# A change to a kernel

A Trainium2 kernel in raw Bass. Each change is traced through the code before it is run; then its result is given, and at the end why.

## The inputs

From the reference program:

~~~python
D_MODEL = 1024
BATCH = 1
SEQ = 256
DEPTH = 2
GRID_W = 64
CTX_LEN = 256
N_MIXERS = 2
N_SSD_LAYERS = (DEPTH + 1) // 2
N_ATTN_LAYERS = DEPTH // 2
EPS = 1e-6
SSD_EXPAND = 2
D_INNER = SSD_EXPAND * D_MODEL
SSD_HEAD_DIM = 64
SSD_HEADS = D_INNER // SSD_HEAD_DIM
SSD_GROUPS = 4
SSD_HEADS_PER_GROUP = SSD_HEADS // SSD_GROUPS
D_STATE = 128
CONV_W = 5
CHUNK = 128
D_CONV_CH = D_INNER + 2 * SSD_GROUPS * D_STATE
D_IN_PROJ = 2 * D_INNER + 2 * SSD_GROUPS * D_STATE + 2 * SSD_HEADS
DA_HEADS = D_MODEL // 128
DA_HEAD_DIM = 64
DA_V_DIM = 2 * DA_HEAD_DIM
DA_QKV = 3 * DA_HEADS * 2 * DA_HEAD_DIM
Q_BLOCK = 128
ROPE_THETA = 10000.0
ROPE_PAIRS_PER_AXIS = DA_HEAD_DIM // 4
D_FF = -(-8 * D_MODEL // (3 * 256)) * 256
kernel_name = "hybrid_ssd_diffattn_dit_prefix"
~~~

The reference program's inputs, by name, type and shape:

~~~text
x: float32 [1, 256, 1024]
c: float32 [1, 1024]
ctx: float32 [1, 256, 1024]
c_ctx: float32 [1024]
w_ada: float32 [2, 1024, 6144]
b_ada: float32 [2, 6144]
norm1_w: float32 [2, 1024]
norm2_w: float32 [2, 1024]
ssd_w_in: float32 [1, 1024, 5184]
ssd_conv_w: float32 [1, 5, 3072]
ssd_conv_b: float32 [1, 3072]
ssd_a_log: float32 [1, 2, 32]
ssd_dt_bias: float32 [1, 2, 32]
ssd_d: float32 [1, 32]
ssd_norm_w: float32 [1, 2048]
ssd_w_out: float32 [1, 2048, 1024]
da_w_qkv: float32 [1, 1024, 3072]
da_w_o: float32 [1, 1024, 1024]
da_lq1: float32 [1, 64]
da_lk1: float32 [1, 64]
da_lq2: float32 [1, 64]
da_lk2: float32 [1, 64]
da_subln_w: float32 [1, 128]
ffn_w_gate: float32 [2, 1024, 2816]
ffn_w_up: float32 [2, 1024, 2816]
ffn_w_down: float32 [2, 2816, 1024]
final_norm_w: float32 [1024]
~~~

## The kernel

This version passes the check below. Parts that the changes do not touch are left out, as marked.

~~~python
import math
from contextlib import ExitStack
import numpy as np
import concourse.bass as bass
from concourse import mybir
F32 = mybir.dt.float32
F16 = mybir.dt.float16
BF16 = mybir.dt.bfloat16
ALU = mybir.AluOpType
ACT = mybir.ActivationFunctionType
AXX = mybir.AxisListType.X
P = 128
D = 1024
KC = D // P
TC = 256
T = 2 * TC
DI = 2048
NG = 4
# ... lines 19 to 21 left out
QT = DI // NG // P
NCH = T // P
FF = 2816
FC = FF // P
UN = 256
UF = KC * UN
EPS = 1e-6
WS = 64.0
AS = 16.0
# ... lines 31 to 43 left out
K_ID, K_ONE, K_PERM, K_COS, K_SIN, K_SUM, NKEEP = 0, 128, 256, 384, 640, 896, 898
S_TF, S_TB, S_NF, S_NB, NSTAGE = 0, 128, 256, 384, 512
U_SSD0 = 0
U_ZF = 3
U_GRP = U_ZF + 2
U_TAIL = U_GRP + 4 * (NG - 1)
# ... lines 50 to 68 left out
    def __init__(self, base, per=0, i=None):
        self.base, self.per, self.i = base, per, i
        self.slot = base % 2
    def plus(self, k):
        return Unit(self.base + k, self.per, self.i)
# ... lines 74 to 82 left out
def build(nc, cols, keep, stage, xT, wada, wadaT, crow, wdt, wxg, wz, wout, wgu, wdn, wv, wqk, wo, out):
    ctx = ExitStack()
    with ctx:
        def sb(name, shape, dt=F32):
            return ctx.enter_context(nc.sbuf_tensor(name, shape, dt))
        def sem(name):
            return ctx.enter_context(nc.semaphore(name))
# ... lines 90 to 106 left out
        small = sb("small", [P, 64])
        sq = sb("sq", [P, 2, T])
# ... lines 109 to 111 left out
        at = [0]
        def carve(n):
            a = at[0]
            at[0] += n
            assert at[0] <= AR, at[0]
            return arena[:, a:a + n]
        nt = carve(2 * T).rearrange("p (b t) -> p b t", b=2)
        n32 = carve(2 * T).rearrange("p (b t) -> p b t", b=2)
        rdg = carve(T)
# ... lines 121 to 126 left out
        at[0] = mark
# ... lines 128 to 136 left out
        G = carve(16 * T).rearrange("p (q t) -> p q t", q=16)
        pre = carve(2 * 520).rearrange("p (b s t) -> p b s t", b=2, s=2)
        xbc = carve(6 * T).rearrange("p (q t) -> p q t", q=6)
        xD = carve(QT * T).rearrange("p (q t) -> p q t", q=QT)
# ... lines 141 to 148 left out
        dg = carve(4)
        adh = carve(128).bitcast(F16)
# ... lines 151 to 157 stand in the diff
        AROWS = 96
        LDT, DST, DOUT, NEGA, DCH = range(5)
        def by_group(a):
            return a.rearrange("p (a c h) -> p c a h", a=2 * NG, c=NCH)
# ... lines 162 to 171 left out
        at[0] = gb + 8192
        abuf = carve(2 * UF).rearrange("p (b m k) -> p b m k", b=2, m=2)
        adump = carve(4 * D // 2).bitcast(BF16).rearrange("p (a k) -> p a k", a=4)
        at[0] = mark
# ... lines 176 to 179 left out
        at[0] = mark
# ... lines 181 to 202 left out
        ident, ones, perm = kp[:, K_ID:K_ID + P], kp[:, K_ONE:K_ONE + P], kp[:, K_PERM:K_PERM + P]
# ... lines 204 to 207 left out
        def cc(name, a=0, b=None):
            lo, hi = COL[name]
            return col[:, lo + a:(hi if b is None else lo + b)]
        bank = [ctx.enter_context(nc.psum_tensor(f"bank{i}", [P, 512], F32)) for i in range(8)]
        GB = bank[0:4]
        DB = bank[2:4]
        YB, OB, AB = bank[4], bank[5:7], bank[7]
# ... lines 215 to 237 left out
        c_ss, c_rt, c_rr, c_dg, c_bc = [sem(n) for n in ("c_ss", "c_rt", "c_rr", "c_dg", "c_bc")]
        nt_ok, n32_ok, hh_ok, h_ok = sem("nt_ok"), sem("n32_ok"), sem("hh_ok"), sem("h_ok")
# ... lines 240 to 245 stand in the diff
        prg_ok, xD_ok, xdd_ok, hm_ok, bt_ok = [sem(n) for n in ("prg_ok", "xD_ok", "xdd_ok", "hm_ok", "bt_ok")]
        d_mm, e_ok, t_ok, yd = sem("d_mm"), sem("e_ok"), sem("t_ok"), sem("yd")
        yb_ok, y_ok = sem("yb_ok"), sem("y_ok")
        a_mm, a_free = sem("a_mm"), sem("a_free")
        g_ok, gl_ok, gz_ok, gsq = sem("g_ok"), sem("gl_ok"), sem("gz_ok"), sem("gsq")
        gn_t, gn_h, gn_ok = sem("gn_t"), sem("gn_h"), sem("gn_ok")
        sg_ok, a32_ok, ah_ok, al_ok = sem("sg_ok"), sem("a32_ok"), sem("ah_ok"), sem("al_ok")
        v_mmd, v_ok, qk_ok, rot_mm, rope, qkr_ok, lam = [sem(n) for n in ("v_mmd", "v_ok", "qk_ok", "rot_mm", "rope", "qkr_ok", "lam")]
        s_mm, mx_ok, nb_ok, ea_ok, rs_ok, w_t, w_ok = [sem(n) for n in ("s_mm", "mx_ok", "nb_ok", "ea_ok", "rs_ok", "w_t", "w_ok")]
        wt_mm, wt_ok, pv_mm, os_ok = sem("wt_mm"), sem("wt_ok"), sem("pv_mm"), sem("os_ok")
# ... lines 256 to 259 left out
        O_PER = 9
        O_B, O_CB = (0, 0), (1, 0)
# ... lines 262 to 266 left out
        A_PER = 5
        A_ADA = 0
        A_YT = [1, 2, 3, 4]
        SQ_G = KC
        SQ_X = [0, None, SQ_G + 16, SQ_G + 18 + KC, SQ_G + 20 + 2 * KC, SQ_G + 20 + 3 * KC]
        XU = [0, None, 0, KC + 2, 2 * KC + 4, 3 * KC + 4]
        N2, N3, N4, N5 = (2, 3), (4, 5), 6, 7
        HN = {0: 0, 2: 1, 3: 2, 4: 3, 5: 4, 6: 5}
        HALF = [(0, TC), (TC, T)]
# ... lines 276 to 278 left out
        def pre_tile(tile):
            return px[:, tile - 2] if 2 <= tile < 5 else pre[:, tile % 2]
# ... lines 281 to 334 left out
        def _(act):
# ... lines 336 to 342 left out
            def cvt(u, n=UF):
                cvt_half(u, 0, 0, n // 2, 1)
                cvt_half(u, 1, n // 2, n)
# ... lines 346 to 363 left out
            def h_part(n, h, between):
                t0, t1 = HALF[h]
                at = HN[n] * KC
                for k in range(KC):
# ... lines 368 to 370 left out
                    act.activation(n32[:, k % 2, t0:t1], nt[:, k % 2, t0:t1], ACT.Identity, scale=wsc[:, k, h:h + 1],
                                   bias=wsh[:, k, h:h + 1]).then_inc(n32_ok, 1)
# ... lines 373 to 390 left out
            def evac_pre(u, g, tile, b):
                act.wait_ge(unit_done, u.half + (UD + 2))
                if tile == 0:
                    act.wait_ge(conv_ok, g * 6 + 2)
                if tile == 5:
# ... lines 396 to 401 stand in the diff
                    act.activation(zp[:, 2 * k + m, :], banks[m][:, :], ACT.Silu, scale=1.0 / (WS * AS)).then_inc(zp_ok, 1)
            def silu_xbc(g, tile):
# ... lines 404 to 410 stand in the diff
                act.wait_ge(d_mm, n + 1)
                act.wait_ge(yd, g * 8 + (2 * c + hq + 1))
                for h in range(4):
                    i = act.activation(E[:, hq, d, h, :], DB[q % 2][:, h * P:(h + 1) * P], ACT.Exp, scale=1.0 / DS,
                                       bias=PRg[:, NEGA, 2 * c + d, 4 * hq + h:4 * hq + h + 1])
                i.then_inc(e_ok, 1)
            def z_out(u):
                act.wait_ge(unit_done, u.half + (UD + 2))
                for m in range(2):
                    act.activation(zs[:, m, :], GB[m][:, :], ACT.Silu, scale=1.0 / (WS * AS)).then_inc(zs_ok, 1)
            def square_z(p):
                for m in range(2):
                    act.wait_ge(ssd, SQ_G + 2 * p + m - 1)
                    act.activation(sq[:, m, :], G[:, SQ_ORDER[p][m], :], ACT.Square).then_inc(sqd, 1)
            def ada_parts(g):
                act.wait_ge(ap_mm, g * 2 + 3)
# ... lines 427 to 432 stand in the diff
                act.activation(cb.rearrange("p c l -> p (c l)"), OB[1][:, :], ACT.Copy).then_inc(o_free[1], 1)
# ... lines 434 to 440 stand in the diff
                    act.activation(Hs[:, k, :], OB[k][:, :], ACT.Copy).then_inc(o_free[k], 1)
            def group(g, u):
# ... lines 443 to 468 stand in the diff
                silu_xbc(g + 1, 4)
                act.wait_ge(g_ok, g * 2 + 1)
                z_out(u.plus(3))
                silu_xbc(g + 1, 5)
            def last_group(g, u):
                prepare(g, u)
                exps(g, 0, 2)
# ... lines 476 to 504 left out
                act.activation(sqB, G[:, 12:16, TC:TC + P], ACT.Square).then_inc(gsq, 1)
                act.wait_ge(crow_in, 16)
                act.activation(araw[:, :], araw[:, :], ACT.Silu).then_inc(srow_ok, 1)
                z_out(u.plus(2))
                act.wait_ge(gz_ok, 3)
                act.activation(sqC, G[:, 12:16, TC + P:T], ACT.Square).then_inc(gsq, 1)
                act.wait_ge(gl_ok, 6)
                square_z(7)
# ... lines 513 to 519 stand in the diff
            act.wait_ge(s2z_ok, 1)
            act.activation(s2w[:, :, 0:2], cc("cvec").rearrange("p (k b) -> p k b", b=2), ACT.Silu).then_inc(s2_ok, 1)
# ... lines 522 to 564 left out
            cvt(Unit(U_SSD0 + 1))
            act.wait_ge(in_stage, 16)
            act.activation(masks[:, 0:2, :], stg[:, S_TF:S_TF + 256].rearrange("p (a l) -> p a l", a=2), ACT.Copy).then_inc(masks_ok, 1)
            act.activation(negm[:, :, :], stg[:, S_NF:S_NF + 256].rearrange("p (a l) -> p a l", a=2), ACT.Copy).then_inc(masks_ok, 1)
            u = Unit(U_SSD0)
# ... lines 570 to 575 stand in the diff
            act.wait_ge(dta, 1)
            act.activation(de, de, ACT.Exp, scale=-1.0).then_inc(dta, 1)
            act.activation(da, cc("alog"), ACT.Exp).then_inc(dta, 1)
# ... lines 579 to 584 stand in the diff
            act.activation(ldt, ldt, ACT.Ln).then_inc(ln_ok, 1)
# ... lines 586 to 591 stand in the diff
                act.activation(AT[0:AROWS, d, :], (YB, AB)[d][0:AROWS, :], ACT.Copy).then_inc(at_hi, 1)
            act.wait_ge(A_mm, 1)
            act.activation(PR[:, DOUT].rearrange("p c h -> p (c h)"), OB[1][:, 0:256], ACT.Exp, scale=1.0 / DS).then_inc(aexp, 1)
            act.activation(PR[:, DCH].rearrange("p c h -> p (c h)"), OB[1][:, 256:512], ACT.Exp, scale=1.0 / DS).then_inc(aexp, 1)
# ... lines 596 to 660 left out
            def v_out(b, m):
# ... lines 662 to 665 left out
                act.activation(v[:, 2 * m:2 * m + 2, b * UN:(b + 1) * UN], GB[m][:, :].rearrange("p (c f) -> p c f", c=2), ACT.Copy,
                               scale=1.0 / (WS * AS)).then_inc(v_ok, 1)
# ... lines 668 to 774 left out
        def _(ve):
# ... lines 776 to 784 left out
            def cvt(u, n=UF):
                cvt_half(u, 0, 0, n // 2)
                cvt_half(u, 1, n // 2, n)
# ... lines 788 to 793 left out
            def ada_out(g):
                ve.wait_ge(a_mm, g * A_PER + (A_ADA + 3))
                at_ = bass.ds(g * 4 + 2 * ADA_FIRST, 4)
                ve.tensor_tensor(adaf[:, at_, :], AB[:, 0:8].rearrange("p (c b) -> p c b", b=2),
                                 cc("bada")[:, at_][:, :, None].to_broadcast([P, 4, 2]), ALU.add).then_inc(a_free, 1)
# ... lines 799 to 828 left out
            def h_part(n, h, between):
                t0, t1 = HALF[h]
                at = HN[n] * KC
# ... lines 832 to 894 left out
            def columns0(p):
                ks = slice(2 * p, 2 * p + 2)
# ... lines 897 to 908 left out
            for k in range(1, KC, 2):
                columns0(k // 2)
                for b, a, e in [(0, 0, TC), (1, TC, T)]:
                    i = ve.tensor_scalar(nx[:, k, a:e], nx[:, k, a:e], wsc[:, k, b:b + 1], wsh[:, k, b:b + 1], ALU.mult, ALU.add)
                i.then_inc(n0_dve, 1)
                lo0(k - 1)
                lo0(k)
            cvt(Unit(U_SSD0 + 1))
# ... lines 917 to 934 stand in the diff
                ve.tensor_tensor(pick[rows, 4:32], pick[rows, 4:32], ident[rows, 32 * part:32 * part + 28], ALU.subtract).then_inc(step_ok, 1)
            ve.wait_ge(dt_mm, 1)
            db = cc("dtb")
            ve.scalar_tensor_tensor(dx.rearrange("p (c h) -> p c h", c=NCH), OB[0][:, 0:256].rearrange("p (c h) -> p c h", c=NCH),
                                    1.0 / (WS * AS), db[:, None, :].to_broadcast([P, NCH, 64]), ALU.mult, ALU.add).then_inc(dtv, 1)
            conv_tile(0, 0)
            cvt(Unit(U_SSD0 + 2))
# ... lines 942 to 956 left out
            step(ve.tensor_tensor(dr.rearrange("p (c h) -> p c h", c=NCH), dtf.rearrange("p (c h) -> p c h", c=NCH),
                                  da[:, None, :].to_broadcast([P, NCH, 64]), ALU.mult))
            drv = dr.rearrange("p (c a h) -> p c a h", c=NCH, a=2 * NG)
# ... lines 960 to 962 left out
                return b[:, :].rearrange("p (h f) -> p h f", h=HG)
# ... lines 964 to 969 stand in the diff
                ve.wait_ge(a_mm, g * A_PER + (A_YT[c] + 3))
                ve.tensor_tensor(G[:, bass.ds(g * QT, QT), c * P:(c + 1) * P], AB[:, :].rearrange("p (q l) -> p q l", q=QT),
                                 xD[:, :, c * P:(c + 1) * P], ALU.add).then_inc(a_free, 1)
            def from_chunk(g, c):
                ve.wait_ge(yd, g * 8 + (2 * c + 4))
                ve.wait_ge(a_free, g * A_PER + (A_YT[c] + 2))
                gs = G[:, bass.ds(g * QT, QT), c * P:(c + 1) * P]
                ve.tensor_tensor(gs, gs, YB[:, :].rearrange("p (q l) -> p q l", q=QT), ALU.add).then_inc(yb_ok, 1)
            def half_chunk(g, c, q):
                if c == 0 and q == 0:
                    ve.wait_ge(o_free[1], g * O_PER + (O_CB[1] + 2))
                n = g * 8 + (2 * c + q)
                ve.wait_ge(e_ok, g * 16 + (4 * c + 2 * q + 4))
                ve.tensor_tensor(E[:, q, 0], E[:, q, 0], E[:, q, 1], ALU.add).then_inc(tsum, 1)
                ve.wait_ge(tsum, n + 1)
                ve.tensor_tensor(E[:, q, 0], E[:, q, 0], cb[:, c, None, :].to_broadcast([P, 4, P]), ALU.mult).then_inc(t_ok, 1)
            def off(g, c):
                one = len(YOFF[c]) == 1
                for d in sorted(YOFF[c]):
                    f = YOFF[c][d][1]
                    dst = ys[:, c % 2, :] if one else (ya, yb)[d]
                    ve.wait_ge(o_mm[d], g * O_PER + (f + 1))
                    ve.tensor_tensor(dst.rearrange("p (h f) -> p h f", h=HG), wide(OB[d]), per_head(DOUT, c, d), ALU.mult).then_inc(o_free[d], 1)
                    ve.wait_ge(o_free[d], g * O_PER + (f + 2))
                if not one:
                    ve.tensor_tensor(ys[:, c % 2, :], ya, yb, ALU.add).then_inc(y_ok, 1)
            def prepare(g):
                PRf = PR.rearrange("p q c h -> p (q c) h")
                ve.tensor_copy(PRg.rearrange("p q c h -> p (q c) h"), PRf[:, :, bass.ds(g * HG, HG)]).then_inc(prg_ok, 1)
                ve.tensor_copy(ATg[0:AROWS], AT[0:AROWS, :, bass.ds(g * P, P)]).then_inc(prg_ok, 1)
                ve.tensor_copy(dg, cc("dskip")[:, bass.ds(g * QT, QT)]).then_inc(prg_ok, 1)
                ve.wait_ge(prg_ok, g * 3 + 3)
            def x_rows(g, c):
                b, f = O_XT[c]
                ve.wait_ge(o_mm[b], g * O_PER + (f + 1))
                ve.tensor_copy(xt[:, c, :], OB[b][:, :]).then_inc(o_free[b], 1)
            def add_state(g, k):
                b, f = O_ST[k]
                ve.wait_ge(o_mm[b], g * O_PER + (f + 1))
                ve.wait_ge(hm_ok, g * 4 + (k - 1))
                ve.tensor_tensor(Hs[:, k, :], Hs[:, k, :], OB[b][:, :], ALU.add).then_inc(o_free[b], 1)
# ... lines 1011 to 1017 stand in the diff
                ve.wait_ge(yb_ok, (NG - 1) * NCH + c + 2)
                ve.tensor_tensor(G[:, 12:16, a:e], G[:, 12:16, a:e], zp[:, :, a:e], ALU.mult).then_inc(gz_ok, 1)
            def add_part():
                for j in range(4):
                    n = SQ_G + 10 + j
                    ve.wait_ge(sqd, SQ_G + 14)
                    ve.wait_ge(ssd, n)
                    ve.tensor_tensor(ssq[:, 0:TC], ssq[:, 0:TC], sqA[:, j, :], ALU.add).then_inc(ssd, 1)
# ... lines 1026 to 1049 stand in the diff
                cvt(u.plus(2))
# ... lines 1051 to 1098 stand in the diff
            cvt(u.plus(3))
            conv_tile(0, 2)
            cvt(u.plus(4))
# ... lines 1102 to 1105 left out
            ve.scalar_tensor_tensor(nega, OB[1][:, 0:256], -1.0 / DS, dtf, ALU.mult, ALU.add).then_inc(pr_ok, 1)
            ve.wait_ge(pr_ok, 1)
            ve.scalar_tensor_tensor(PR[:, DST].rearrange("p c h -> p (c h)"), OB[1][:, 256:512], 1.0 / DS, nega, ALU.mult, ALU.add).then_inc(pr_ok, 1)
            for d in range(2):
                ve.wait_ge(at_hi, d + 1)
                ve.tensor_tensor(atr[0:AROWS, d, :], (YB, AB)[d][0:AROWS, :], AT[0:AROWS, d, :], ALU.subtract).then_inc(at_rest, 1)
            conv_tile(0, 3)
# ... lines 1113 to 1115 left out
            conv_tile(0, 4)
            cvt(u.plus(5))
# ... lines 1118 to 1127 stand in the diff
            cvt_half(Unit(U_OUT + 1), 0, 0, UF // 2)
            inverse(1, 0)
            cvt_half(Unit(U_OUT + 1), 1, UF // 2, UF)
            gw = small[:, 16:32]
            step(ve.tensor_scalar(gw, cc("gnw"), AS, None, ALU.mult))
            ve.wait_ge(a_free, 1 + 4 * A_PER)
# ... lines 1134 to 1339 left out
        def _(po):
# ... lines 1341 to 1348 left out
            def group(g, more):
# ... lines 1350 to 1361 left out
                def decay(k):
# ... lines 1363 to 1365 left out
                    po.wait_ge(o_free[b], g * O_PER + (f + 2))
                    w = PRg[:, DCH, 2 * c + d, :]
                    po.tensor_tensor(Hs[:, k, :].rearrange("p (h f) -> p h f", h=HG), Hs[:, frm, :].rearrange("p (h f) -> p h f", h=HG),
                                     w[:, :, None].to_broadcast([P, HG, HP]), ALU.mult).then_inc(hm_ok, 1)
# ... lines 1370 to 1387 stand in the diff
                group(g, True)
            group(NG - 1, False)
            po.wait_ge(yb_ok, NG * NCH + 1)
            for b in range(2):
                po.dma_start(abuf[:, b], wadaT[b]).then_inc(abuf_in[b], 16)
            with po.Fori(0, (48 - ADA_PE) // 2 - 1) as i:
                for b in range(2):
                    po.wait_ge(ada_sum, i * 2 + (b + 1))
# ... lines 1396 to 1402 stand in the diff
                        pe.wait_ge(lo_done, u.half + (LO + 1 + j // 4))
# ... lines 1404 to 1409 stand in the diff
                        pe.matmul(o, wh[:, u.slot, wsl], ahi[:, k, a:e], start=st, stop=False)
                        pe.matmul(o, wh[:, u.slot, wsl], alo[:, k, a:e], start=False, stop=False)
                        i = pe.matmul(o, wl[:, u.slot, wsl], ahi[:, k, a:e], start=False, stop=en)
                    if early is None and not quiet and j in (3, j0 + len(ks) - 1):
                        i.then_inc(unit_done, inc)
                    if early is not None and k == last:
                        i.then_inc(early, 1)
                    if hooks and j in hooks:
                        hooks[j]()
            H = (hh, hl)
# ... lines 1420 to 1426 left out
            def ada_part(g, b):
                pe.wait_ge(araw_in, g * 32 + (16 * b + 16))
                if b == 0:
                    pe.wait_ge(a_free, g * A_PER + (A_ADA + 1))
                for n in range(2):
                    for q in range(4):
                        k = 4 * n + q
                        i = pe.matmul(AB[32 * q:32 * q + 2, b * UN:(b + 1) * UN], s2[:, k, :], araw[:, k * UN:(k + 1) * UN],
                                      start=(n == 0), stop=(n == 1))
                i.then_inc(ap_mm, 1)
            def ada_turn(g):
                pe.wait_ge(ap_ok, g + 1)
                for c in range(4):
                    i = pe.matmul(AB[:, 2 * c:2 * c + 2], ys[:, 0, c * P:(c + 1) * P], sum4, start=True, stop=True)
                i.then_inc(a_mm, 1)
# ... lines 1442 to 1524 left out
            pe.wait_ge(pre_ok, 4)
            gemm(Unit(U_ZF), [(0, GB[2][:, :]), (1, GB[3][:, :])], H, range(KC), 0, KC - 1)
            pe.wait_ge(at_rest, 2)
            gemm(Unit(U_ZF + 1), [(0, YB[:, :]), (1, AB[:, :])], H, range(KC), 0, KC - 1)
            pe.wait_ge(dtv, 1)
# ... lines 1530 to 1535 stand in the diff
                def x_turn(c):
                    b, f = O_XT[c]
                    if c == 0:
                        pe.wait_ge(xbc_ok, g * 6 + 6)
                    o_turn(b, f)
# ... lines 1541 to 1558 stand in the diff
                    if k == 0:
                        pe.wait_ge(o_free[0], g * O_PER + (O_B[1] + 2))
                    pe.wait_ge(xdd_ok, g * 6 + (k + 1))
                    o_turn(b, f)
                    pe.matmul(OB[b][:, :], Bt[:, c * P:(c + 1) * P], xdd[:, k % 2, :], start=True, stop=True).then_inc(o_mm[b], 1)
                def exponents(c, q):
# ... lines 1565 to 1578 left out
                def within(c, hq):
# ... lines 1580 to 1590 left out
                def from_states(c):
                    for d in sorted(YOFF[c]):
                        k, f = YOFF[c][d]
                        sb_, sf = O_ST[k]
                        pe.wait_ge(o_free[sb_], g * O_PER + (sf + 2))
                        if c == 0:
                            pe.wait_ge(bt_ok, g + 1)
                        o_turn(d, f)
                        pe.matmul(OB[d][:, :], Cc[:, c * P:(c + 1) * P], Hs[:, k, :], start=True, stop=True).then_inc(o_mm[d], 1)
                def y_turn(c):
                    if len(YOFF[c]) == 1:
                        for d in YOFF[c]:
                            pe.wait_ge(o_free[d], g * O_PER + (YOFF[c][d][1] + 2))
                    else:
                        pe.wait_ge(y_ok, g * 2 + (c - 1))
                    pe.wait_ge(a_free, g * A_PER + (A_YT[c] + 1))
                    for q in range(QT):
                        i = pe.transpose(AB[:, q * P:(q + 1) * P], ys[:, c % 2, q * P:(q + 1) * P], ident)
                    i.then_inc(a_mm, 1)
# ... lines 1610 to 1644 stand in the diff
                        for j, hook in hooks[k].items():
                            at_ = (8 * k + j) * 3 // 4
                            spread[at_ // 8].setdefault(at_ % 8, []).append(hook)
                    hooks = [{j: (lambda run=run: [hook() for hook in run]) for j, run in h.items()} for h in spread]
# ... lines 1649 to 1662 stand in the diff
            for c, part in ((2, sqB), (3, sqC)):
                pe.wait_ge(gsq, c - 1)
                for j in range(4):
                    pe.matmul(OB[0][:, c:c + 1], part[:, j, :], ones[:, 0:1], start=(c == 2 and j == 0), stop=False, skip_group_check=True)
            pe.wait_ge(ssd, SQ_G + 16)
            for c in (2, 3, 0, 1):
                i = pe.matmul(OB[0][:, c:c + 1], ssq[:, c * P:(c + 1) * P], ones[:, 0:1], start=False, stop=True, skip_group_check=True)
# ... lines 1670 to 1687 left out
            for hf in range(2):
                gemm(Unit(U_OUT + 6 + hf), lat_banks, (gh, gl), range(8 * hf, 8 * hf + 8), 0, 15, t0=TC,
                     hooks=({5: lambda: half_sum(N2[0], SQ_X[2] + 6, 0)}, {0: lambda: half_bcast(N2[0], 0)})[hf])
            def ffn(layer, ugu, udn, t0, h0):
                n0 = layer * FC
                if layer == 0:
                    pe.wait_ge(sg_ok, n0 + 2)
                    pe.wait_ge(a32_ok, n0 + 2)
                    for h, (a, e) in enumerate(HALF):
                        for s in range(2):
                            gemm(Unit(ugu + s), [(j, GB[2 * s + j][:, a:e]) for j in range(2)], H, range(KC), 0, KC - 1, t0=a, t1=e,
                                 ready=(h_ok, h0 + h * KC) if s == 0 else None, quiet=not h,
                                 hooks={4: lambda: half_sum(N2[1], SQ_X[2] + 6, 1), 7: lambda: half_bcast(N2[1], 1)} if (h, s) == (0, 1) else None)
# ... lines 1701 to 1710 left out
                for m in range(4 if layer else 3):
# ... lines 1712 to 1714 left out
                    for k, (a, b) in enumerate(DNK):
                        gemm(Unit(udn + 3 * m + k), banks, (ah, al), range(a, b), 0, FC - 1, t0=t0,
                             ready=(al_ok, 2 + n0 + a) if m == 0 else None)
# ... lines 1718 to 1723 left out
            both = [(j, o, TC, T) for j, o in lat_banks]
# ... lines 1725 to 1727 left out
            for k in (1, 2):
                gemm(Unit(U_DN0 + 9 + k), lat_banks, (ah, al), range(*DNK[k]), 0, FC - 1, t0=TC,
                     hooks=({4: lambda: half_sum(N3[0], SQ_X[3] + 6, 0)}, {0: lambda: half_bcast(N3[0], 0)})[k - 1])
# ... lines 1731 to 1829 left out
            def o_turn(j):
                hq, qb = j // 2, j % 2
                pe.wait_ge(on_ok, j + 1)
                for h in range(4):
                    t = pe.transpose(OTB[j][:, h * P:(h + 1) * P], osb[:, qb, 4 * hq + h, :], ident)
                t.then_inc(ot_mm, 1)
# ... lines 1836 to 1862 left out
    pairs, width, grid = 16, TC, 64
# ... lines 1864 to 1882 left out
    cw, cb = a["ssd_conv_w"][0], a["ssd_conv_b"][0]
# ... lines 1884 to 1906 left out
        both = np.concatenate([w_in[:, B0 + g * P:B0 + (g + 1) * P], w_in[:, C0 + g * P:C0 + (g + 1) * P]], axis=1)
# ... lines 1908 to 1912 left out
    gate, up = a["ffn_w_gate"], a["ffn_w_up"]
# ... lines 1914 to 1932 left out
~~~

## The check

Each version is built for the chip and then run in the instruction-level simulator with its race detector on. The run must end, and the outputs must be finite and agree with the reference within bounds. A version can fail by a data race, a semaphore race, a deadlock, NaN or inf, wrong values, a read of memory that it has not written, or a refusal by the build. The simulator fills memory that was never written with NaN and refuses most reads of bytes that still belong to an earlier tile. The race detector takes semaphore waits and drains, with what follows from them, as order. Queue order serves between TensorE's matmuls and transposes, except in the row-tile case below; on another engine it does not order a compute instruction's write after an earlier compute instruction's read, whatever the distance. It also counts as data races, when nothing orders them, two engines on one PSUM bank and 32-partition quadrant, reads included; two matmuls from different row tiles of one tiling mode into one bank and quadrant; and two Pool instructions in which different Q7 cores both read or both write the same 16 partitions, the cores being counted from each operand's start partition. A wait on an engine's compute instruction covers its earlier compute instructions. Most reads of SBUF or PSUM bytes last written under another tensor's name are refused, padding included.

## Change 1, to the kernel above

~~~diff
--- before.py
+++ after.py
@@ -151,7 +151,8 @@
         adl = carve(128).bitcast(F16)
         AT = carve(512).bitcast(BF16).rearrange("p (d t) -> p d t", d=2)
         ATg = carve(128).bitcast(BF16).rearrange("p (d l) -> p d l", d=2)
-        acc = [rdg, carve(T)]
+        acc = [rdg, carve(T), sq[:, 0, :], sq[:, 1, :]]
+        cwg = small[:, 8:44]
         pick = carve(16).bitcast(BF16)
         atr = Hs[:, 0:2, :]
         atm = Hs[:, 2:4, :].bitcast(BF16)[:, :, 0:512]
@@ -240,6 +241,7 @@
         xup = sem("xup")
         dth_ok, dtl_ok, dt_mm, dta, dtv, adt_ok = [sem(n) for n in ("dth_ok", "dtl_ok", "dt_mm", "dta", "dtv", "adt_ok")]
         A_mm, aexp, pr_ok, pads_ok = sem("A_mm"), sem("aexp"), sem("pr_ok"), sem("pads_ok")
+        cw_ok, tap_ok = sem("cw_ok"), sem("tap_ok")
         pre_ok, conv, conv_ok, xbc_ok, zs_ok = [sem(n) for n in ("pre_ok", "conv", "conv_ok", "xbc_ok", "zs_ok")]
         o_mm = [sem("o_mm0"), sem("o_mm1")]
         o_free = [sem("o_free0"), sem("o_free1")]
@@ -396,6 +398,16 @@
                     act.wait_ge(conv_ok, g * 6 + (2 + 2))
                 act.activation(pre_tile(tile)[:, :, 2:258], GB[b][:, :].rearrange("p (s t) -> p s t", s=2), ACT.Copy,
                                scale=1.0 / (WS * AS)).then_inc(pre_ok, 1)
+            def tap(g, tile):
+                n = g * 6 + tile
+                act.wait_ge(pre_ok, n + 1)
+                if isinstance(g, int):
+                    cw, at = cc("conv"), tile * 6
+                else:
+                    act.wait_ge(cw_ok, g)
+                    cw, at = cwg, tile * 6
+                act.activation(acc[tile % 4].rearrange("p (s t) -> p s t", s=2), pre_tile(tile)[:, :, 2:258], ACT.Identity,
+                               scale=cw[:, at + 2:at + 3], bias=cw[:, at + 5:at + 6]).then_inc(tap_ok, 1)
             def z_first(k, banks):
                 act.wait_ge(unit_done, Unit(U_ZF + k).half + (UD + 2))
                 for m in range(2):
@@ -404,7 +416,7 @@
                 act.wait_ge(conv_ok, g * 6 + (tile + 3))
                 if tile == 0 and not isinstance(g, int):
                     act.wait_ge(xD_ok, g * QT)
-                act.activation(xbc[:, tile, :], acc[tile % 2], ACT.Silu).then_inc(xbc_ok, 1)
+                act.activation(xbc[:, tile, :], acc[tile % 4], ACT.Silu).then_inc(xbc_ok, 1)
             def exps(g, c, q):
                 n = g * 16 + (4 * c + q)
                 d, hq = q % 2, q // 2
@@ -427,6 +439,7 @@
                 act.activation(ys[:, 0, :], AB[:, :], ACT.Copy).then_inc(ap_ok, 1)
             def prepare(g, u):
                 ada_load(g * 2 + ADA_FIRST, g * 2)
+                cvt(u.plus(1))
                 act.wait_ge(o_mm[0], g * O_PER + (O_B[1] + 1))
                 act.activation(Bt, OB[0][:, :], ACT.Copy).then_inc(o_free[0], 1)
                 act.wait_ge(o_mm[1], g * O_PER + (O_CB[1] + 1))
@@ -434,7 +447,6 @@
                 act.activation(Cc, xbc[:, 1, :], ACT.Copy).then_inc(bt_ok, 1)
                 exps(g, 0, 0)
                 exps(g, 0, 1)
-                cvt(u.plus(1))
             def first_states(g):
                 for k in range(2):
                     act.wait_ge(o_mm[k], g * O_PER + (O_ST[k][1] + 1))
@@ -443,26 +455,31 @@
                 prepare(g, u)
                 exps(g, 0, 2)
                 ada_load(g * 2 + (ADA_FIRST + 1), g * 2 + 1)
+                exps(g, 0, 3)
                 first_states(g)
-                exps(g, 0, 3)
                 evac_pre(u, g + 1, 0, 0)
                 evac_pre(u, g + 1, 1, 1)
+                tap(g + 1, 0)
+                tap(g + 1, 1)
                 ada_parts(g)
                 cvt(u.plus(2))
-                for q in range(3):
+                for q in range(4):
                     exps(g, 1, q)
                 evac_pre(u.plus(1), g + 1, 2, 0)
                 evac_pre(u.plus(1), g + 1, 3, 1)
-                exps(g, 1, 3)
-                silu_xbc(g + 1, 0)
-                silu_xbc(g + 1, 1)
+                tap(g + 1, 2)
+                tap(g + 1, 3)
                 cvt(u.plus(3))
                 for q in range(4):
                     exps(g, 2, q)
+                silu_xbc(g + 1, 0)
+                silu_xbc(g + 1, 1)
+                silu_xbc(g + 1, 2)
+                silu_xbc(g + 1, 3)
                 evac_pre(u.plus(2), g + 1, 4, 0)
                 evac_pre(u.plus(2), g + 1, 5, 1)
-                silu_xbc(g + 1, 2)
-                silu_xbc(g + 1, 3)
+                tap(g + 1, 4)
+                tap(g + 1, 5)
                 cvt(u.plus(4))
                 for q in range(4):
                     exps(g, 3, q)
@@ -513,7 +530,7 @@
                 sqrt_ahead()
                 cvt_half(u.plus(4), 0, 0, UF // 2)
                 cvt_half(u.plus(4), 1, UF // 2, UF)
-            for s, n in [(e_ok, 2), (sg_ok, 2), (v_ok, 4), (qk_ok, 1), (ea_ok, 2), (wt_ok, 1), (os_ok, 1), (zs_ok, 1)]:
+            for s, n in [(e_ok, 2), (sg_ok, 2), (v_ok, 4), (qk_ok, 1), (ea_ok, 2), (wt_ok, 1), (os_ok, 1), (zs_ok, 2)]:
                 act.sem_inc(s, n)
             act.wait_ge(in_col, 16)
             act.activation(s2[:, :, :], cc("cvec").rearrange("p (k b) -> p k b", b=2), ACT.Silu).then_inc(s2_ok, 1)
@@ -570,6 +587,8 @@
             act.wait_ge(pads_ok, 3)
             evac_pre(u, 0, 0, 0)
             evac_pre(u, 0, 1, 1)
+            tap(0, 0)
+            tap(0, 1)
             cvt(u.plus(2))
             act.wait_ge(dtv, 1)
             act.activation(de, dx, ACT.Abs).then_inc(dta, 1)
@@ -579,6 +598,8 @@
             silu_xbc(0, 0)
             evac_pre(u.plus(1), 0, 2, 2)
             evac_pre(u.plus(1), 0, 3, 3)
+            tap(0, 2)
+            tap(0, 3)
             cvt(u.plus(3))
             ldt = PR[:, LDT].rearrange("p c h -> p (c h)")
             act.wait_ge(adt_ok, 1)
@@ -586,6 +607,8 @@
             silu_xbc(0, 1)
             evac_pre(u.plus(2), 0, 4, 0)
             evac_pre(u.plus(2), 0, 5, 1)
+            tap(0, 4)
+            tap(0, 5)
             cvt(u.plus(4))
             act.wait_ge(at_mm, 1)
             for d in range(2):
@@ -917,18 +940,18 @@
             def conv_tile(g, tile):
                 src = pre_tile(tile)
                 n = g * 6 + tile
-                base = g * 36 + tile * 6
-                cw = cc("conv")
-                ac = acc[tile % 2].rearrange("p (s t) -> p s t", s=2)
-                ve.wait_ge(pre_ok, n + 1)
-                if not (isinstance(g, int) and tile < 2):
-                    ve.wait_ge(xbc_ok, n - 1)
-                ve.tensor_scalar(ac, src[:, :, 0:TC], cw[:, bass.ds(base, 1)], cw[:, bass.ds(base + 5, 1)],
-                                 ALU.mult, ALU.add).then_inc(conv, 1)
-                for j in range(1, 5):
-                    ve.wait_ge(conv, n * 4 + j)
-                    ve.scalar_tensor_tensor(ac, src[:, :, j:j + TC], cw[:, bass.ds(base + j, 1)], ac, ALU.mult,
-                                            ALU.add).then_inc(conv if j < 4 else conv_ok, 1)
+                cw = cc("conv") if isinstance(g, int) else cwg
+                ac = acc[tile % 4].rearrange("p (s t) -> p s t", s=2)
+                ve.wait_ge(tap_ok, n + 1)
+                for i, j in enumerate((0, 1, 3, 4)):
+                    if i:
+                        ve.wait_ge(conv, n * 3 + i)
+                    at = tile * 6 + j
+                    ve.scalar_tensor_tensor(ac, src[:, :, j:j + TC], cw[:, at:at + 1], ac, ALU.mult,
+                                            ALU.add).then_inc(conv if i < 3 else conv_ok, 1)
+            def conv_columns(g):
+                ve.tensor_copy(cwg, cc("conv")[:, bass.ds(g * 36, 36)]).then_inc(cw_ok, 1)
+                ve.wait_ge(cw_ok, g)
             ve.wait_ge(pick_ok, 3)
             for part in range(3):
                 rows = slice(32 * part, 32 * part + 32)
@@ -964,6 +987,17 @@
             def per_head(q, c, d):
                 a = PRg[:, q, 2 * c + d, :]
                 return a[:, :, None].to_broadcast([P, HG, HP])
+            def chunk_first(g, c):
+                if c == 0:
+                    ve.wait_ge(xD_ok, g * QT + QT)
+                ve.wait_ge(yd, g * 8 + (2 * c + 4))
+                ve.tensor_tensor(G[:, bass.ds(g * QT, QT), c * P:(c + 1) * P], YB[:, :].rearrange("p (q l) -> p q l", q=QT),
+                                 xD[:, :, c * P:(c + 1) * P], ALU.add).then_inc(yb_ok, 1)
+            def state_second(g, c):
+                ve.wait_ge(a_mm, g * A_PER + (A_YT[c] + 3))
+                ve.wait_ge(yb_ok, g * NCH + (c + 2))
+                gs = G[:, bass.ds(g * QT, QT), c * P:(c + 1) * P]
+                ve.tensor_tensor(gs, gs, AB[:, :].rearrange("p (q l) -> p q l", q=QT), ALU.add).then_inc(a_free, 1)
             def from_state(g, c):
                 if c == 0:
                     ve.wait_ge(xD_ok, g * QT + QT)
@@ -1011,7 +1045,7 @@
             def gate(p):
                 for m in range(2):
                     q = Z_LAST[p] * 2 + m
-                    ve.wait_ge(zs_ok, 2 * (NG - 1) + 2 * p + m + 2)
+                    ve.wait_ge(zs_ok, 2 * (NG - 1) + 2 * p + m + 3)
                     ve.tensor_tensor(G[:, q, :], G[:, q, :], zs[:, m, :], ALU.mult).then_inc(gl_ok, 1)
             def gate_part(c, a, e):
                 ve.wait_ge(zp_ok, 4)
@@ -1026,24 +1060,61 @@
             def add_z(p):
                 for m in range(2):
                     add_square(SQ_G + 2 * p + m, 0, m)
-            def group(g, u, more):
-                prepare(g)
+            def group(g, u):
+                conv_columns(g + 1)
+                cvt(u.plus(1))
                 x_rows(g, 0)
                 x_rows(g, 1)
                 half_chunk(g, 0, 0)
                 x_rows(g, 2)
                 x_rows(g, 3)
+                half_chunk(g, 0, 1)
+                add_state(g, 2)
+                conv_tile(g + 1, 0)
+                add_state(g, 3)
+                add_state(g, 4)
+                add_state(g, 5)
+                ada_out(g)
+                half_chunk(g, 1, 0)
+                chunk_first(g, 0)
+                cvt(u.plus(2))
+                off(g, 0)
+                half_chunk(g, 1, 1)
+                conv_tile(g + 1, 1)
+                state_second(g, 0)
+                off(g, 1)
+                chunk_first(g, 1)
+                conv_tile(g + 1, 2)
+                state_second(g, 1)
+                half_chunk(g, 2, 0)
+                cvt(u.plus(3))
+                off(g, 2)
+                conv_tile(g + 1, 3)
+                half_chunk(g, 2, 1)
+                chunk_first(g, 2)
+                state_second(g, 2)
+                conv_tile(g + 1, 4)
+                half_chunk(g, 3, 0)
+                off(g, 3)
+                cvt(u.plus(4))
+                half_chunk(g, 3, 1)
+                prepare(g + 1)
+                from_state(g, 3)
+                conv_tile(g + 1, 5)
+                from_chunk(g, 3)
+            def last_group(g, u):
+                x_rows(g, 0)
+                x_rows(g, 1)
                 cvt(u.plus(1))
+                half_chunk(g, 0, 0)
+                x_rows(g, 2)
+                x_rows(g, 3)
                 half_chunk(g, 0, 1)
                 add_state(g, 2)
                 add_state(g, 3)
-                if more:
-                    conv_tile(g + 1, 0)
-                else:
-                    add_z(0)
+                add_z(0)
                 add_state(g, 4)
-                if not more:
-                    gate(0)
+                gate(0)
                 add_state(g, 5)
                 ada_out(g)
                 off(g, 0)
@@ -1051,48 +1122,28 @@
                 half_chunk(g, 1, 0)
                 from_state(g, 0)
                 from_chunk(g, 0)
-                if more:
-                    conv_tile(g + 1, 1)
-                else:
-                    add_z(1)
+                add_z(1)
                 off(g, 1)
                 half_chunk(g, 1, 1)
-                if more:
-                    conv_tile(g + 1, 2)
                 from_state(g, 1)
-                if more:
-                    cvt(u.plus(3))
                 half_chunk(g, 2, 0)
                 from_chunk(g, 1)
                 off(g, 2)
-                if more:
-                    conv_tile(g + 1, 3)
-                else:
-                    gate_part(1, 0, TC)
-                    gate(1)
-                    add_z(2)
+                gate_part(1, 0, TC)
+                gate(1)
+                add_z(2)
                 half_chunk(g, 2, 1)
-                if more:
-                    conv_tile(g + 1, 4)
                 from_state(g, 2)
-                if not more:
-                    add_z(3)
+                add_z(3)
                 from_chunk(g, 2)
-                if not more:
-                    gate_part(2, TC, TC + P)
-                    cvt(u.plus(3))
+                gate_part(2, TC, TC + P)
+                cvt(u.plus(3))
                 half_chunk(g, 3, 0)
-                if not more:
-                    add_z(4)
+                add_z(4)
                 off(g, 3)
-                if more:
-                    cvt(u.plus(4))
-                else:
-                    add_part()
+                add_part()
                 half_chunk(g, 3, 1)
                 from_state(g, 3)
-                if more:
-                    conv_tile(g + 1, 5)
                 from_chunk(g, 3)
             u = Unit(U_SSD0)
             conv_tile(0, 1)
@@ -1118,10 +1169,11 @@
             conv_tile(0, 5)
             ve.wait_ge(aexp, 3)
             ve.wait_ge(at_ok, 2)
+            prepare(0)
             with ve.Fori(0, NG - 1) as g:
-                group(g, Unit(U_GRP, 4, g), True)
+                group(g, Unit(U_GRP, 4, g))
             ve.wait_ge(g_ok, 2 * (NG - 1) + 1)
-            group(NG - 1, Unit(U_TAIL), False)
+            last_group(NG - 1, Unit(U_TAIL))
             gate_part(3, TC + P, T)
             gate(2)
             add_z(7)
@@ -1370,18 +1422,18 @@
                 po.wait_ge(a_free, g * A_PER + 1)
                 for k in range(4):
                     summand(k)
-                for q in range(QT):
-                    po.tensor_scalar(xD[:, q, :], xbc[:, 2 + q, :], dg[:, q:q + 1], 0.0, ALU.mult, ALU.add).then_inc(xD_ok, 1)
                 decay(2)
                 decay(3)
                 summand(4)
                 decay(4)
                 summand(5)
                 decay(5)
+                for q in range(QT):
+                    po.tensor_scalar(xD[:, q, :], xbc[:, 2 + q, :], dg[:, q:q + 1], 0.0, ALU.mult, ALU.add).then_inc(xD_ok, 1)
                 if more:
                     po.wait_ge(yb_ok, g * NCH + (NCH + 1))
                     for m in range(2):
-                        po.wait_ge(zs_ok, g * 2 + (m + 2))
+                        po.wait_ge(zs_ok, g * 2 + (m + 3))
                         gs = G[:, bass.ds(g * QT + m, 1), :]
                         po.tensor_tensor(gs, gs, zs[:, m, None, :], ALU.mult).then_inc(g_ok, 1)
             with po.Fori(0, NG - 1) as g:
@@ -1396,7 +1448,7 @@
                     po.dma_start(abuf[:, b], wadaT[i * 2 + (b + 2)]).then_inc(abuf_in[b], 16)
         @block.tensor
         def _(pe):
-            def gemm(u, outs, acts, ks, first, last, width=UN, hooks=None, t0=0, t1=T, ready=None, also=(), early=None, quiet=False, j0=0, inc=1):
+            def gemm(u, outs, acts, ks, first, last, width=UN, hooks=None, t0=0, t1=T, ready=None, also=(), early=None, quiet=False, j0=0, inc=1, second=None):
                 ahi, alo = acts
                 for j, k in enumerate(ks, j0):
                     if j % 4 == 0:
@@ -1404,6 +1456,8 @@
                     if ready is not None:
                         pe.wait_ge(ready[0], ready[1] + j + 1)
                     for m, o, a, e in [(m, o, t0, t1) for m, o in outs] + list(also):
+                        if second is not None and j == 0 and m == 1:
+                            pe.wait_ge(*second)
                         wsl = slice(j * width + m * P, j * width + (m + 1) * P)
                         st = k == first
                         en = k == last
@@ -1530,6 +1584,17 @@
             pe.wait_ge(aexp, 2)
             pe.wait_ge(pr_ok, 2)
             pe.wait_ge(zp_ok, 2)
+            def b_and_cb(g):
+                pe.wait_ge(xbc_ok, g * 6 + 2)
+                pe.wait_ge(o_free[O_B[0]], g * O_PER + (O_B[1] + 1))
+                for c in range(NCH):
+                    i = pe.transpose(OB[0][:, c * P:(c + 1) * P], xbc[:, 0, c * P:(c + 1) * P], ident)
+                i.then_inc(o_mm[0], 1)
+                pe.wait_ge(o_free[O_CB[0]], g * O_PER + (O_CB[1] + 1))
+                for c in range(NCH):
+                    cs = slice(c * P, (c + 1) * P)
+                    i = pe.matmul(OB[1][:, cs], xbc[:, 0, cs], xbc[:, 1, cs], start=True, stop=True)
+                i.then_inc(o_mm[1], 1)
             def group(g, u, more):
                 def o_turn(b, f):
                     pe.wait_ge(o_free[b], g * O_PER + (f + 1))
@@ -1541,18 +1606,6 @@
                     for q in range(QT):
                         i = pe.transpose(OB[b][:, q * P:(q + 1) * P], xbc[:, 2 + q, c * P:(c + 1) * P], ident)
                     i.then_inc(o_mm[b], 1)
-                def b_turn():
-                    pe.wait_ge(xbc_ok, g * 6 + 2)
-                    o_turn(*O_B)
-                    for c in range(NCH):
-                        i = pe.transpose(OB[0][:, c * P:(c + 1) * P], xbc[:, 0, c * P:(c + 1) * P], ident)
-                    i.then_inc(o_mm[0], 1)
-                def cb_mm():
-                    o_turn(*O_CB)
-                    for c in range(NCH):
-                        cs = slice(c * P, (c + 1) * P)
-                        i = pe.matmul(OB[1][:, cs], xbc[:, 0, cs], xbc[:, 1, cs], start=True, stop=True)
-                    i.then_inc(o_mm[1], 1)
                 def state(k):
                     c, d = ST[k]
                     b, f = O_ST[k]
@@ -1610,35 +1663,63 @@
                 def exp_pair(c):
                     exponents(c, 0)
                     exponents(c, 1)
-                hooks = [{0: lambda: (b_turn(), cb_mm()),
-                          1: lambda: exp_pair(0),
-                          2: lambda: (x_turn(0), x_turn(1)),
-                          3: lambda: ada_part(g, 0),
-                          4: lambda: (x_turn(2), x_turn(3), exponents(0, 2)),
-                          5: lambda: state(0),
-                          6: lambda: (state(1), exponents(0, 3)),
-                          7: lambda: (within(0, 0), state(2), ada_part(g, 1))},
-                         {0: lambda: state(3),
-                          1: lambda: within(0, 1),
-                          2: lambda: state(4),
-                          3: lambda: (state(5), ada_turn(g)),
-                          4: lambda: (exp_pair(1), from_states(0)),
-                          6: lambda: (from_states(1), exponents(1, 2), y_turn(0)),
-                          7: lambda: (within(1, 0), exponents(1, 3))},
-                         {1: lambda: y_turn(1),
-                          2: lambda: exp_pair(2),
-                          3: lambda: within(1, 1),
-                          4: lambda: (from_states(2), exponents(2, 2)),
-                          5: lambda: within(2, 0),
-                          6: lambda: exponents(2, 3),
-                          7: lambda: (y_turn(2), exp_pair(3))},
-                         {0: lambda: within(2, 1),
-                          1: lambda: (from_states(3), exponents(3, 2)),
-                          2: lambda: within(3, 0),
-                          3: lambda: exponents(3, 3),
-                          4: lambda: y_turn(3),
-                          6: lambda: within(3, 1)},
-                         None]
+                if more:
+                    hooks = [{1: lambda: exp_pair(0),
+                              2: lambda: (x_turn(0), x_turn(1)),
+                              3: lambda: ada_part(g, 0),
+                              4: lambda: (exponents(0, 2), x_turn(2), x_turn(3), exponents(0, 3)),
+                              5: lambda: state(0),
+                              6: lambda: state(1),
+                              7: lambda: (within(0, 0), state(2), ada_part(g, 1))},
+                             {0: lambda: state(3),
+                              1: lambda: within(0, 1),
+                              2: lambda: (state(4), exp_pair(1)),
+                              3: lambda: (state(5), ada_turn(g)),
+                              4: lambda: (exponents(1, 2), from_states(0)),
+                              5: lambda: (within(1, 0), exponents(1, 3)),
+                              6: lambda: from_states(1),
+                              7: lambda: (y_turn(0), within(1, 1))},
+                             {0: lambda: exp_pair(2),
+                              1: lambda: y_turn(1),
+                              2: lambda: exponents(2, 2),
+                              3: lambda: (within(2, 0), exponents(2, 3)),
+                              4: lambda: from_states(2),
+                              6: lambda: y_turn(2),
+                              7: lambda: (within(2, 1), exp_pair(3))},
+                             {0: lambda: from_states(3),
+                              1: lambda: exponents(3, 2),
+                              2: lambda: within(3, 0),
+                              3: lambda: (y_turn(3), exponents(3, 3)),
+                              6: lambda: within(3, 1),
+                              7: lambda: b_and_cb(g + 1)}]
+                else:
+                    hooks = [{1: lambda: exp_pair(0),
+                              2: lambda: (x_turn(0), x_turn(1)),
+                              3: lambda: ada_part(g, 0),
+                              4: lambda: (x_turn(2), x_turn(3), exponents(0, 2)),
+                              5: lambda: state(0),
+                              6: lambda: (state(1), exponents(0, 3)),
+                              7: lambda: (within(0, 0), state(2), ada_part(g, 1))},
+                             {0: lambda: state(3),
+                              1: lambda: within(0, 1),
+                              2: lambda: state(4),
+                              3: lambda: (state(5), ada_turn(g)),
+                              4: lambda: (exp_pair(1), from_states(0)),
+                              6: lambda: (from_states(1), exponents(1, 2), y_turn(0)),
+                              7: lambda: (within(1, 0), exponents(1, 3))},
+                             {1: lambda: y_turn(1),
+                              2: lambda: exp_pair(2),
+                              3: lambda: within(1, 1),
+                              4: lambda: (from_states(2), exponents(2, 2)),
+                              5: lambda: within(2, 0),
+                              6: lambda: exponents(2, 3),
+                              7: lambda: (y_turn(2), exp_pair(3))},
+                             {0: lambda: within(2, 1),
+                              1: lambda: (from_states(3), exponents(3, 2)),
+                              2: lambda: within(3, 0),
+                              3: lambda: exponents(3, 3),
+                              4: lambda: y_turn(3),
+                              6: lambda: within(3, 1)}]
                 if not more:
                     spread = [{} for _ in range(3)]
                     for k in range(4):
@@ -1649,14 +1730,14 @@
                 both = [(0, GB[0][:, :]), (1, GB[1][:, :])]
                 pe.wait_ge(pre_ok, g * 6 + 6)
                 for k in range(4 if more else 3):
-                    if more:
-                        if k == 0:
-                            pe.wait_ge(zs_ok, g * 2 + 1)
-                        else:
-                            pe.wait_ge(pre_ok, g * 6 + (6 + 2 * k))
+                    if not more or k == 0:
+                        z = (2 * g) + (2 * k if not more else 0)
+                        pe.wait_ge(zs_ok, z + 1)
+                        second = (zs_ok, z + 1)
                     else:
-                        pe.wait_ge(zs_ok, 2 * g + 1 + 2 * k)
-                    gemm(u.plus(k), both, H, range(KC), 0, KC - 1, hooks=hooks[k])
+                        pe.wait_ge(pre_ok, g * 6 + (5 + 2 * k))
+                        second = (pre_ok, g * 6 + (6 + 2 * k))
+                    gemm(u.plus(k), both, H, range(KC), 0, KC - 1, hooks=hooks[k], second=second)
             with pe.Fori(0, NG - 1) as g:
                 group(g, Unit(U_GRP, 4, g), True)
             group(NG - 1, Unit(U_TAIL), False)
~~~

### Trace

1. Hunks in order.
- `acc` grows to four slots, with `sq[:, 0, :]` and `sq[:, 1, :]` as slots 2 and 3. `cwg = small[:, 8:44]` is new.
- New semaphores `cw_ok` and `tap_ok`.
- ACT gets `tap`, which writes the centre tap plus bias into `acc[tile % 4]`. `silu_xbc` reads `acc[tile % 4]`.
- ACT `prepare` moves `cvt(u.plus(1))` up. ACT `group` is reordered. `zs_ok` is primed with 2 instead of 1.
- ACT prologue gets taps for tiles 0 to 5.
- VectorE `conv_tile` does four accumulating taps after `tap_ok`. `conv_columns` copies 36 columns.
- `chunk_first` and `state_second` are new. `gate` waits one higher on `zs_ok`.
- VectorE `group` is split into `group` and `last_group`; `prepare` moves to the end of the previous group.
- Pool moves the `xD` loop after the decays; its `zs_ok` wait is one higher.
- PE `gemm` gets `second`, a wait before the m == 1 matmul at j == 0. `b_and_cb` moves to unit 3 of the previous group. The group's bank waits are rewritten.

2. `acc` slots. `tap(g+1, 4)` writes `acc[0]`, last read by `silu_xbc(g+1, 0)` on the same engine. Does anything order that read before the write? `tap` does `act.wait_ge(pre_ok, n + 1)`, an increment of ACT's own evacuation, which is issued after `silu_xbc(g+1, 0..3)`. A wait on a compute instruction covers its engine's earlier compute instructions, so the read is covered. The same wait covers `acc[1]` for tile 5 and slots 0 to 3 at the next group. VectorE's writes are covered by `conv_ok` in `silu_xbc`.

3. `conv` counts. There are three increments of `conv` per tile and one of `conv_ok`: `ve.wait_ge(conv, n * 3 + i)` for i = 1, 2, 3 at n = 0 gives 1, 2, 3; at n = 23 it gives 70, 71, 72. The total is 72 after 24 tiles. `tap_ok` goes to n + 1 with one tap per tile. These agree.

4. `cwg`. `conv_columns(g + 1)` increments `cw_ok` to g + 1 and both engines wait for that number. The writer is therefore before its readers. The write-after-read side: at g = 1 the copy follows the last `scalar_tensor_tensor` of `conv_tile(1, 5)`, which reads `cw[:, 34:35]` on VectorE. Between them is only `from_chunk(0, 3)`, waiting on `yd` 8 (PE's `within(3, 1)`) and `a_free` 6 (`from_state(0, 3)`, issued before that tile). Neither covers the last tap, whose signal is `conv_ok`, and queue order does not order a VectorE write after a read. Unless the loop's end orders it, which is not printed, this is a race. ACT's reads are covered by `tap_ok`. The later `gw = small[:, 16:32]` comes after all groups.

5. `prepare(g + 1)` rewrites `PRg`, `ATg` and `dg` during group g. Readers: ACT's last exponentials are covered by `half_chunk(g, 3, 1)`, whose wait is `e_ok` g*16 + 18 with a prime of 2, so all 16. PE's `ATg` reads precede those through `d_mm`. VectorE's `off(g, 3)` waits on its own `o_free`. Pool's decays and `xD` are covered by `xD_ok` g*4 + 4 in `chunk_first(g, 0)`, since `xD` is now last of them. Nothing is left over here.

6. `xbc` and `xD`. `silu_xbc(g+1, 0)` waits `xD_ok` (g+1)*4, so Pool's later `xD` reads end first. Pool rewrites `xD` only after waiting `yb_ok` g*4 + 5, the last `from_chunk`. Covered.

7. `chunk_first` and `state_second`. For c = 0, `yd` 4 with base 2 means both half chunks; `yb_ok` then goes from 1 to 2, and `state_second` waits 2. At c = 2 it waits 4 after three increments. `a_free` still gets five per group. The final `yb_ok` comes from `from_chunk(g, 3)`, after every `state_second`, so Pool's reading of `G` is after them.

8. Deadlock, middle group. PE unit 1 needs `pre_ok` for tile 0; ACT gives it after `first_states`, whose states are hooks 5 and 6 of unit 0. Unit 2 `within(2, 1)` at j = 7 needs `half_chunk(g, 2, 1)`, after `conv_tile(g+1, 3)`, whose tap follows unit 1's evacuation. ACT's `silu_xbc(g+1, 3)` needs only that convolution. `b_and_cb(g + 1)` needs `xbc_ok` for tiles 0 and 1, issued before unit 3, and all O slots free, the last by `off(g, 3)` from hook 0 of unit 3. No cycle shows in the printed lines.

9. `cb` and `Bt`. `b_and_cb(g+1)` follows `within(3, 1)` on PE, so ACT's rewrite of `cb` after `o_mm[1]` is behind `within(3, 1)`; `cb` is read by VectorE's `half_chunk`, and the wait in `within` is left out.

10. Bank waits for k = 1, 2, 3 with `more`. First wait `pre_ok` g*6 + 5 + 2k: at g = 0, k = 1 that is 7, tile 0's evacuation out of bank 0. `second` is 8, tile 1's evacuation out of bank 1. At k = 3 the numbers are 11 and 12. Each bank has its own count, as it should.

11. Bank waits for k = 0, and for every unit of the last group. The lines are `z = (2 * g) + (2 * k if not more else 0)`, `pe.wait_ge(zs_ok, z + 1)` and `second = (zs_ok, z + 1)`. The base of `zs_ok` is now 2, which `(zs_ok, 2)` sets and which Pool's g*2 + m + 3 and `gate`'s 2*(NG-1) + 2p + m + 3 confirm. After group 0's `z_out`, m = 0 brings it to 3 and m = 1 to 4. PE in group 1 waits for 2*1 + 1 = 3, which is the silu out of `GB[0]`. `second` is 3 again, already met. Nothing then says that the silu out of `GB[1]` (increment to 4) has ended when the m = 1 matmul starts writing `GB[1]`.

12. Could another wait cover it? Before that matmul PE waits `pre_ok` 12, ACT's evacuation of tile 5, issued before `z_out`. `lo_done` for this unit comes from VectorE's `cvt(u.plus(4))`, which follows ACT's `cvt(u.plus(4))` and stands before `half_chunk(g, 3, 1)`, hence before `z_out`. `b_and_cb` waits on `xbc_ok` for tiles 0 and 1 and on `o_free`, both earlier too. The first wait past `z_out` is `x_turn`'s `xbc_ok` g*6 + 6, at hook 2, too late for j = 0. With the old prime of 1, the value 2g + 1 meant both banks; with the new prime it means one.

13. So PE's write and ACT's read of bank 1, on all four quadrants, are unordered from g = 1. The Trainium skill's PSUM page says any two engines on one bank and quadrant at once collide, with no arbitration. In the last group the same holds at z = 6, 8 and 10: waits of 7, 9 and 11 where both evacuations give 8, 10 and 12.

14. Weighing. Counts, buffers and hook order otherwise close. The missing order on `GB[1]` is present whatever the timing, as the matmul is allowed after the first of two silus; the `cwg` rewrite is a second, weaker case of the same kind. Both surface as unordered accesses, at the start of group 1, before values could be compared. The forecast is a data race, in PSUM bank 1.

Verdict before the run: it fails with a data race (chance of passing: 4 in 100).

### Result

The version deadlocked.

~~~text
DeadlockException: Deadlock detected!
simulate(): machine quiescent with 40 timeline(s) still parked — deadlock:
  core 0 I-2365: parked on SemWait { wait: SyncWait { sync_type: semaphore, id: 179, ant_name: Some("o_mm0"), wait_mode: sem_ge_reg, wait_value: None, wait_reg: Some("DVE_tmp_2362") }, receive_overhead_ns: 7 }
  core 0 I-4285: parked on SemWait { wait: SyncWait { sync_type: semaphore, id: 181, ant_name: Some("o_free0"), wait_mode: sem_ge_reg, wait_value: None, wait_reg: Some("Pool_tmp_4282") }, receive_overhead_ns: 35 }
  core 0 I-5024: parked on SemWait { wait: SyncWait { sync_type: semaphore, id: 181, ant_name: Some("o_free0"), wait_mode: sem_ge_reg, wait_value: None, wait_reg: Some("PE_tmp_5021") }, receive_overhead_ns: 29 }
[cut]
~~~

## Trying a fix

Three timelines are shown, the rest cut: VectorE waits on `o_mm0`, Pool and PE on `o_free0`. Change 1 took `b_turn` and `cb_mm` out of unit 0's hooks; `b_and_cb(g + 1)` in unit 3 serves groups 1 to 3 only. Nothing calls `b_and_cb(0)`. In group 0 ACT's `prepare` therefore waits for `o_mm[0]` at 1, so `Bt` never frees bank 0. PE's `x_turn(0)` likely stops in `o_turn` on `o_free0`, VectorE's `x_rows(g, 0)` on `o_mm0`. A repair has to issue that pair once before the loop, after the printed `aexp` and `pr_ok` waits. Two faults the trace found stand behind this one: `second` needs `z + 2` (steps 11 to 13), and the `cwg` copy needs a wait on `conv_ok` (step 4).

~~~diff
--- before.py
+++ after.py
@@ -951,4 +951,5 @@
                                             ALU.add).then_inc(conv if i < 3 else conv_ok, 1)
             def conv_columns(g):
+                ve.wait_ge(conv_ok, g * 6 + 2)
                 ve.tensor_copy(cwg, cc("conv")[:, bass.ds(g * 36, 36)]).then_inc(cw_ok, 1)
                 ve.wait_ge(cw_ok, g)
@@ -1734,9 +1735,10 @@
                         z = (2 * g) + (2 * k if not more else 0)
                         pe.wait_ge(zs_ok, z + 1)
-                        second = (zs_ok, z + 1)
+                        second = (zs_ok, z + 2)
                     else:
                         pe.wait_ge(pre_ok, g * 6 + (5 + 2 * k))
                         second = (pre_ok, g * 6 + (6 + 2 * k))
                     gemm(u.plus(k), both, H, range(KC), 0, KC - 1, hooks=hooks[k], second=second)
+            b_and_cb(0)
             with pe.Fori(0, NG - 1) as g:
                 group(g, Unit(U_GRP, 4, g), True)
~~~

The call waits for `xbc_ok` 2 and for the primed `o_free` values of 1, all reached in the prologue, and lifts both `o_mm` counts to 1 as ACT expects. `z + 2` is met by the prime of 2 at g = 0 and by each second silu later. `conv_ok`, whose base is 2, stands at g * 6 + 2 once the earlier groups' tiles are done. The main risk is a left-out use of `small`, `sq` or `zs_ok` that conflicts. Chance of passing: 77 in 100.

The patched version passed the check.

The passing run confirms that `b_and_cb(0)` ends the deadlock. It cures the fault, and the whole reordering is kept. The `z + 2` and `conv_ok` hunks ran only together with it, so no run shows that either is needed; the code supports both, the `conv_ok` wait unless the loop's end, which is not printed, already gives that order. The tie of the PE wait to `x_turn(0)` and of the VectorE wait to `x_rows(g, 0)` rests on left-out lines. The patched version was not run on a chip.

## Why change 1 failed

The rule is the code's own semaphore arithmetic: a wait for a count needs a producer that can run before it. Before the change, `b_turn` and `cb_mm` stood in hook 0 of every group, group 0 included, so each group's waits had their own producer. After it, the first call lay behind the stalled turn in the same PE stream. A chip would hang too: the Trainium skill's hang page lists unsatisfiable semaphore waits among the causes of a hang.

The trace in hindsight. Step 8 is where it went wrong. It tested "Deadlock, middle group" only and closed with "No cycle shows in the printed lines"; step 9 likewise took `b_and_cb(g+1)` as given. Neither asked who produces for g = 0. VectorE has its first call before the loop, the printed `prepare(0)`; PE goes from the definition of `b_and_cb` to `group` and then to `with pe.Fori(0, NG - 1) as g:` with no such call. Three calls against four groups of waits showed the hang. Step 14's "Counts, buffers and hook order otherwise close" is false for the same reason, and its forecast of a data race rests on it.

Steps 11 to 13 name a `GB[1]` gap that the arithmetic supports, and the patched version closes it with `second = (zs_ok, z + 2)`. Step 4's `cwg` gap is closed there by `ve.wait_ge(conv_ok, g * 6 + 2)`: for the argument 2 it is 14, all taps through `conv_tile(1, 5)`. The failing run stopped in group 0, before either could occur, so neither race was shown by a run. Step 4 also misstates a wait: `from_chunk(0, 3)` waits for `yd` 10, not 8.

To carry over. When a change moves a loop's producer one iteration ahead (`g` becomes `g + 1`), count its calls against the consumers' waits and trace the first trip on each engine, looking for the call before the loop that serves iteration 0.
